# A change to a kernel

A Trainium2 kernel in raw Bass. Each change is traced through the code before it is run; then its result is given, and at the end why.

## The inputs

From the reference program:

~~~python
D_MODEL = 1024
BATCH = 1
SEQ = 4096
DEPTH = 1
CHUNK = 64
N_MIXERS = 4
HEAD_DIM = 64
W_MIX = D_MODEL
N_HEADS = W_MIX // HEAD_DIM
N_KV_HEADS = 4
KV_W = N_KV_HEADS * HEAD_DIM
SWA_WINDOW = 128
SWA_PREV_CHUNKS = SWA_WINDOW // CHUNK - 1
CHUNK_PREV = 8
REL_CLIP = 128
CONV_WIDTH = 3
N_MEM = 256
MEM_HEADS = 4
MEM_HEAD_DIM = 128
MEM_W = MEM_HEADS * MEM_HEAD_DIM
BRANCH_W = W_MIX + MEM_W
DECAY_LORA = 64
ICLR_LORA = 64
RWKV_HEADS = N_HEADS
RWKV_HEAD_DIM = HEAD_DIM
GN_EPS = 64e-5
NORM_EPS = 1e-6
NEG_INF = -1e30
P_A = 3 * W_MIX
P_B = W_MIX + 2 * KV_W
P_C = 3 * W_MIX
P_D = 3 * W_MIX + DECAY_LORA + ICLR_LORA
P_MIX = (P_A, P_B, P_C, P_D)
kernel_name = 'interleaved_chunk_causal_hybrid_trunk'
_drawn_inputs = setup_inputs
def setup_inputs(seed: int = 0) -> dict:
    key = jax.random.key(seed)
    ks = jax.random.split(key, 26)
    f32 = jnp.float32
    def nrm(k, shape, scale):
        return jax.random.normal(k, shape, f32) * scale
    n_a, n_b, n_c, n_d = _n_of(0), _n_of(1), _n_of(2), _n_of(3)
    extra = BRANCH_W + MEM_W
    return {
        'x': nrm(ks[0], (BATCH, SEQ, D_MODEL), 1.0),
        'mem': nrm(ks[1], (BATCH, N_MEM, D_MODEL), 1.0),
        'pre_norm': 1.0 + nrm(ks[2], (DEPTH, D_MODEL), 0.1),
        'post_norm': 1.0 + nrm(ks[3], (DEPTH, D_MODEL), 0.1),
        'mem_norm': 1.0 + nrm(ks[4], (DEPTH, D_MODEL), 0.1),
        'w_mem_kv': nrm(ks[5], (DEPTH, D_MODEL, 2 * MEM_W), D_MODEL ** -0.5),
        'w_out': nrm(ks[6], (DEPTH, BRANCH_W, D_MODEL), BRANCH_W ** -0.5),
        'w_in_a': nrm(ks[7], (n_a, D_MODEL, P_A + extra), D_MODEL ** -0.5),
        'conv_a': nrm(ks[8], (n_a, CONV_WIDTH, W_MIX), CONV_WIDTH ** -0.5),
        'w_in_b': nrm(ks[9], (n_b, D_MODEL, P_B + extra), D_MODEL ** -0.5),
        'sinks_b': nrm(ks[10], (n_b, N_HEADS), 1.0),
        'w_in_c': nrm(ks[11], (n_c, D_MODEL, P_C + extra), D_MODEL ** -0.5),
        'relbias_c': nrm(ks[12], (n_c, N_HEADS, 2 * REL_CLIP + 1), 0.5),
        'w_in_d': nrm(ks[13], (n_d, D_MODEL, P_D + extra), D_MODEL ** -0.5),
        'mu_d': jax.random.uniform(ks[14], (n_d, P_D), f32, 0.0, 1.0),
        'w0_d': jax.random.uniform(ks[15], (n_d, W_MIX), f32, -2.0, 4.0),
        'w2_d': nrm(ks[16], (n_d, DECAY_LORA, W_MIX), DECAY_LORA ** -0.5),
        'a0_d': nrm(ks[17], (n_d, W_MIX), 0.5),
        'a2_d': nrm(ks[18], (n_d, ICLR_LORA, W_MIX), ICLR_LORA ** -0.5),
        'kk_d': 0.85 + nrm(ks[19], (n_d, W_MIX), 0.1),
        'ka_d': 1.0 + nrm(ks[20], (n_d, W_MIX), 0.1),
        'rk_d': nrm(ks[21], (n_d, W_MIX), 0.1),
        'lnw_d': 1.0 + nrm(ks[22], (n_d, W_MIX), 0.1),
        'lnb_d': nrm(ks[23], (n_d, W_MIX), 0.02),
    }
def setup_inputs(seed=0):
    import zlib
    import numpy as np
    out = dict(_drawn_inputs(seed))
    spreads = {}
    factors = {'mem_norm': 7.083}
    for name, (base, spread) in spreads.items():
        noise = np.random.default_rng([zlib.crc32(name.encode()), seed]).standard_normal(out[name].shape)
        drawn = base * np.exp(spread * noise) if base else spread * noise
        out[name] = __import__('jax').numpy.asarray(drawn.astype(out[name].dtype))
    for name, factor in factors.items():
        out[name] = (out[name] * factor).astype(out[name].dtype)
    return out
~~~

## The kernel

This version passes the check below. Parts that the changes do not touch are left out, as marked.

~~~python
from contextlib import ExitStack
import concourse.bass as bass
from concourse import mybir
P = 128
D = 1024
SEQ = 4096
TILE = 512
NT = SEQ // TILE
SUB = TILE // P
KT = D // P
CH = D // P
CONV = 3
HALO = CONV - 1
MH = 4
HD = 128
NM = 256
MT = NM // P
# ... lines 18 to 23 stand in the diff
PAIR_BLOCKS = 2 * HEAD_BLOCKS
IN_BLOCKS = MH * HEAD_BLOCKS
OUT_BLOCKS = BT * D // BLOCK
TILE_BLOCKS = IN_BLOCKS + OUT_BLOCKS
AHEAD = 3
RAW = 2
RING = AHEAD + 1
# ... lines 31 to 39 stand in the diff
    ALU = mybir.AluOpType
    ACT = mybir.ActivationFunctionType
    AX = mybir.AxisListType
    ds = bass.ds
    with ExitStack() as ctx:
        def sb(name, shape, dt=f32):
            return ctx.enter_context(nc.sbuf_tensor(name, [P] + list(shape), dt))
        def sem(name):
            return ctx.enter_context(nc.semaphore(name))
        w_raw = sb("w_raw", [RAW, BLOCK])
        w_hi = sb("w_hi", [RING, BLOCK], f32r)
        w_lo = sb("w_lo", [RING, BLOCK], f32r)
        h_hi = sb("h_hi", [KT, TILE], f32r)
        h_lo = sb("h_lo", [KT, TILE], f32r)
        g_hi = sb("g_hi", [BT, TILE], f32r)
        g_lo = sb("g_lo", [BT, TILE], f32r)
        k_hi = sb("k_hi", [MH, NM], f32r)
        k_lo = sb("k_lo", [MH, NM], f32r)
        v_hi = sb("v_hi", [MT, MH * HD], f32r)
        v_lo = sb("v_lo", [MT, MH * HD], f32r)
        vh_hi = sb("vh_hi", [MT, HD], f32r)
        vh_lo = sb("vh_lo", [MT, HD], f32r)
        q_hi = sb("q_hi", [TILE], f32r)
# ... lines 63 to 87 stand in the diff
        yrs = sb("yrs", [SUB])
        rmax = sb("rmax", [SUB])
        nmax = sb("nmax", [SUB])
        rsum = sb("rsum", [SUB])
        rinv = sb("rinv", [SUB])
        psum = ctx.enter_context(nc.psum_tensor("banks", [P, 8, HALF], f32))
# ... lines 94 to 118 stand in the diff
        q_hi_done = sem("q_hi_done")
        q_lo_done = sem("q_lo_done")
# ... lines 121 to 126 left out
        turned_done = sem("turned_done")
        pt_hi_done = sem("pt_hi_done")
        pt_lo_done = sem("pt_lo_done")
        pv_done = sem("pv_done")
        c_done = sem("c_done")
        halo_in = sem("halo_in")
        z_done = sem("z_done")
# ... lines 134 to 137 left out
        b_used = sem("b_used")
        silu_done = sem("silu_done")
        gated = sem("gated")
        g_hi_done = sem("g_hi_done")
        g_lo_done = sem("g_lo_done")
        y_left_done = sem("y_left_done")
        y_right_done = sem("y_right_done")
        ysq_done = sem("ysq_done")
# ... lines 146 to 148 left out
        y_scaled = sem("y_scaled")
        y_final = sem("y_final")
        block = ctx.enter_context(nc.Block())
        def per_tile(i):
            return len(range(i, SUB, RES))
        def flat(ap):
            return ap.rearrange("p a b -> p (a b)")
        @block.sync
# ... lines 157 to 162 stand in the diff
                load(m, m % RAW, blocks[m])
            with sp.Fori(0, NT) as t:
                with sp.Fori(0, TILE_BLOCKS // RAW) as pair:
                    for i in range(RAW):
                        m = NKV + t * TILE_BLOCKS + pair * RAW + i
                        sp.wait_ge(w_lo_done, m - RAW + 1)
                        src = blocks[ds(NKV + pair * RAW + i, 1), :, :].rearrange("a p n -> p (a n)")
# ... lines 170 to 187 stand in the diff
                pool.dma_start(x_res[:, s % RES, :], x[ds((t * SUB + s) * P, P), :]).then_inc(x_res_dma[s % RES], 16)
            def tile(t, more):
# ... lines 190 to 199 stand in the diff
                    pool.dma_start(out[ds((t * SUB + s) * P, P), :], x_res[:, s % RES, :]).then_inc(out_dma[s % RES], 16)
                    if s + RES < SUB:
                        pool.wait_ge(out_dma[s], (t * 2 + 1) * 16)
                        pool.sem_inc(pool_passed, 1)
# ... lines 204 to 210 stand in the diff
        @block.scalar
        def _(act):
            def hi_of(m_half, m, slot):
# ... lines 214 to 257 stand in the diff
            def head_step(t, hp, i):
                h = t * MH + hp * 2 + i
                j = h * 2
                n = NKV + t * TILE_BLOCKS + hp * PAIR_BLOCKS + i * HEAD_BLOCKS
                half = NKV // 2 + t * (TILE_BLOCKS // 2) + hp * (PAIR_BLOCKS // 2) + i * (HEAD_BLOCKS // 2)
                def ahead(p):
                    a = i * HEAD_BLOCKS + p + AHEAD
# ... lines 265 to 271 stand in the diff
                def hi_of_gated(item, dst):
                    act.wait_ge(gated, CREDIT + h * 3 + item + 1)
                    nc.scalar.activation(dst, mix[:], ACT.Copy).then_inc(g_hi_done, 1)
                ahead(Q)
                came(Q)
                nc.scalar.activation(q_hi[:], psum[:, 0, :], ACT.Copy).then_inc(q_hi_done, 1)
                ahead(C0)
                came(C0)
                act.wait_ge(z_done, CREDIT + j)
# ... lines 281 to 286 stand in the diff
                for s in range(SUB):
# ... lines 288 to 334 stand in the diff
                        act.wait_ge(y_right_done, t * (SUB - 1) + s + 1)
# ... lines 336 to 342 stand in the diff
            with act.Fori(0, NT - 1) as t:
                with act.Fori(0, MH // 2) as hp:
# ... lines 345 to 347 left out
            with act.Fori(0, MH // 2) as hp:
                for i in range(2):
                    head_step(NT - 1, hp, i)
            out_step(NT - 1, False)
        @block.vector
        def _(dve):
            def lo_of(m, slot):
# ... lines 355 to 397 stand in the diff
                def ahead(p):
                    a = i * HEAD_BLOCKS + p + AHEAD
                    lo_of(n + p + AHEAD, a % RING)
                def came(p):
                    dve.wait_ge(blocks_done, n + p + 1)
                def make_z(p, jj):
                    j = h * 2 + jj
                    own = hp * 4 + i * 2 + jj
                    halo = flat(z_halo[:, ds(own, 1), :])
                    dve.wait_ge(b_used, CREDIT + j)
                    nc.vector.tensor_scalar(z[:, 0:HALO], halo, 1.0, None, ALU.mult).then_inc(halo_in, 1)
                    came(p)
                    dve.wait_ge(c_done, j + 1)
                    nc.vector.tensor_tensor(z[:, HALO:], psum[:, 2, :], c_sb[:], ALU.mult).then_inc(z_done, 1)
                    dve.wait_ge(halo_in, j + 1)
                    dve.wait_ge(z_done, CREDIT + j + 1)
                    nc.vector.tensor_scalar(halo, z[:, TILE:TILE + HALO], 1.0, None, ALU.mult).then_inc(halo_out, 1)
                def convolve(p, jj):
# ... lines 416 to 418 left out
                    dve.wait_ge(g_lo_done, CREDIT + h * 3 + jj)
                    nc.vector.tensor_scalar(mix[:], z[:, 2:2 + TILE], w[:, 2:3], None, ALU.mult).then_inc(tap2_done, 1)
                    dve.wait_ge(tap2_done, j + 1)
                    nc.vector.scalar_tensor_tensor(out=mix[:], in0=z[:, 1:1 + TILE], scalar=w[:, 1:2], in1=mix[:],
                                                   op0=ALU.mult, op1=ALU.add).then_inc(tap1_done, 1)
                    dve.wait_ge(tap1_done, j + 1)
                    nc.vector.scalar_tensor_tensor(out=mix[:], in0=z[:, 0:TILE], scalar=w[:, 0:1], in1=mix[:],
                                                   op0=ALU.mult, op1=ALU.add).then_inc(tap0_done, 1)
                    came(p)
                    dve.wait_ge(tap0_done, j + 1)
                    nc.vector.tensor_tensor(mix[:], psum[:, 3, :], mix[:], ALU.mult).then_inc(b_used, 1)
                def gate_it(item, silu_n, src, at):
                    dve.wait_ge(silu_done, silu_n)
                    nc.vector.tensor_tensor(mix[:], src, silu[:], ALU.mult).then_inc(gated, 1)
                    dve.wait_ge(g_hi_done, h * 3 + item + 1)
                    nc.vector.tensor_tensor(flat(g_lo[:, ds(at, 1), :]), mix[:],
                                            flat(g_hi[:, ds(at, 1), :]).bitcast(f32), ALU.subtract).then_inc(g_lo_done, 1)
                ahead(Q)
                dve.wait_ge(q_hi_done, h + 1)
                nc.vector.tensor_tensor(q_lo[:], psum[:, 0, :], q_hi[:].bitcast(f32), ALU.subtract).then_inc(q_lo_done, 1)
                ahead(C0)
                for src, dst in ((v_hi, vh_hi), (v_lo, vh_lo)):
                    nc.vector.tensor_scalar(dst[:], src[:, :, ds((hp * 2 + i) * HD, HD)].bitcast(f32), 1.0, None,
# ... lines 442 to 452 stand in the diff
                dve.wait_ge(rinv_done, h + 1)
# ... lines 454 to 469 stand in the diff
                gate_it(1, CREDIT + h * 3 + 2, mix[:], hp * 4 + i * 2 + 1)
                ahead(MG)
                dve.wait_ge(pv_done, h + 1)
                dve.wait_ge(g_lo_done, CREDIT + h * 3 + 2)
# ... lines 474 to 515 stand in the diff
                        head_step(t, hp, i)
                out_step(t, True)
            with dve.Fori(0, MH // 2) as hp:
                for i in range(2):
                    head_step(NT - 1, hp, i)
            out_step(NT - 1, False)
        @block.tensor
        def _(pe):
            def product(dst, left, right, first, last):
                (a, b), (c, d) = left, right
# ... lines 526 to 549 stand in the diff
                    pe.wait_ge(kv_lo_done, MT)
                for kk in range(2):
                    k = (m - MH) * 2 + kk
                    for a in range(MT):
                        rows = [u[:, k, a * P:(a + 1) * P] for u in (g_hi, g_lo)]
                        w = [u[:, m % RING, kk * HALF:(kk + 1) * HALF] for u in (w_hi, w_lo)]
# ... lines 556 to 562 stand in the diff
                n = NKV + t * TILE_BLOCKS + hp * PAIR_BLOCKS + i * HEAD_BLOCKS
                def project(p, bank):
                    slot = (i * HEAD_BLOCKS + p) % RING
                    pe.wait_ge(w_lo_done, n + p + 1)
                    for k in range(KT):
# ... lines 568 to 578 stand in the diff
                head = hp * 2 + i
                keys = [flat(a[:, ds(head, 1), :]) for a in (k_hi, k_lo)]
# ... lines 581 to 615 stand in the diff
                    if not right:
                        step = t * MH + (b if b < MH else MH - 1)
                        pe.wait_ge(g_lo_done, CREDIT + step * 3 + (2 if b < MH else 3))
                    for kk in range(2):
                        k = 2 * b + kk
# ... lines 621 to 643 stand in the diff
                        head_step(t, hp, i)
                out_step(t, True)
            with pe.Fori(0, MH // 2) as hp:
                for i in range(2):
                    head_step(NT - 1, hp, i)
            out_step(NT - 1, False)
def kernel(**inputs):
# ... lines 651 to 662 left out
    order += [wide_block(w_kv, k, MH * HD) for k in range(0, KT, 2)]
    for h in range(MH):
        order.append(proj_block(w_in, q_col + h * P))
        for j in (2 * h, 2 * h + 1):
            order += [proj_block(w_in, col + j * P) for col in (c_col, u_col, b_col, gate_col)]
# ... lines 668 to 681 stand in the diff
    nc = bacc.Bacc("TRN2", target_bir_lowering=False, num_devices=1)
    arrays, args = {}, []
    for name, a in ins.items():
        arrays[f"in_{name}"] = np.ascontiguousarray(a)
# ... lines 686 to 690 left out
~~~

## The check

Each version is built for the chip and then run in the instruction-level simulator with its race detector on. The run must end, and the outputs must be finite and agree with the reference within bounds. A version can fail by a data race, a semaphore race, a deadlock, NaN or inf, wrong values, a read of memory that it has not written, or a refusal by the build. The simulator fills memory that was never written with NaN and refuses most reads of bytes that still belong to an earlier tile.

## Change 1, to the kernel above

~~~diff
--- before.py
+++ after.py
@@ -18,6 +18,8 @@
 BR = D + MH * HD
 BT = BR // P
 HALF = 512
+PAIRS = KT // 2
+MPAIRS = 2
 BLOCK = 1024
 NKV = 2 * MH * HD * D // (P * BLOCK)
 HEAD_BLOCKS = 2 + 2 * 4
@@ -31,9 +33,9 @@
 RES = 3
 EPS = 1e-6
 SCALE = HD ** -0.5
-CREDIT = 1
+CREDIT = 2
 Q, C0, U0, B0, G0, C1, U1, B1, G1, MG = range(HEAD_BLOCKS)
-def trunk(nc, x, mem, pre_g, post_g, mem_g, conv, blocks, out):
+def trunk(nc, x, x_t, mem, in_gains, post_g, conv, blocks, out):
     f32 = mybir.dt.float32
     f32r = mybir.dt.float32r
     bf16 = mybir.dt.bfloat16
@@ -63,25 +65,26 @@
         q_lo = sb("q_lo", [TILE], f32r)
         pt_hi = sb("pt_hi", [MT, TILE], f32r)
         pt_lo = sb("pt_lo", [MT, TILE], f32r)
-        x_in = sb("x_in", [SUB, D])
+        x_in = sb("x_in", [KT, TILE])
         x_res = sb("x_res", [RES, D])
-        pre_gain = sb("pre_gain", [D])
+        mem_in = x_res[:, 0:2, :].rearrange("p a (k m) -> p (a k) m", m=NM)
+        gains = sb("gains", [2, KT])
         post_gain = sb("post_gain", [D])
         y_left = sb("y_left", [SUB, HALF])
         probs = y_left[:, 0:2, :].rearrange("p a (b m) -> p (a b) m", b=2)
-        mem_gain = y_left[:, 2:4, :].rearrange("p a b -> p (a b)")
+        squares = y_left[:].rearrange("p a b -> p (a b)")
+        sq_sum = sb("sq_sum", [2 * TILE])
+        rs_all = sb("rs_all", [TILE])
+        ones = sb("ones", [P])
         conv_w = sb("conv_w", [CH, CONV])
         z_halo = sb("z_halo", [CH, HALO])
         z = sb("z", [HALO + TILE])
         c_sb = sb("c_sb", [TILE])
         mix = sb("mix", [TILE])
         silu = sb("silu", [TILE])
-        junk = sb("junk", [D], bf16)
+        junk = sb("junk", [HALF], bf16)
         ident = sb("ident", [P])
         eps = sb("eps", [1])
-        sq = sb("sq", [SUB])
-        sd = sb("sd", [SUB])
-        rs = sb("rs", [SUB])
         ysq = sb("ysq", [2, SUB])
         yss = sb("yss", [SUB])
         ysd = sb("ysd", [SUB])
@@ -94,25 +97,27 @@
         scores = psum[:, 4:6, :].rearrange("p a (b m) -> p (a b) m", b=2)
         probs_t = psum[:, 6:8, :]
         mem_o = psum[:, 4, :]
-        def turned(s):
-            return psum[:, 4 + 2 * (s % 2):6 + 2 * (s % 2), :].rearrange("p a (b n) -> p (a b) n", b=4)
+        token_sums = psum[:, 5, :]
         w_in_dma = [sem(f"w_in_dma{i}") for i in range(RAW)]
-        x_in_dma = [sem(f"x_in_dma{i}") for i in range(SUB)]
+        x_in_dma = sem("x_in_dma")
         x_res_dma = [sem(f"x_res_dma{i}") for i in range(RES)]
         out_dma = [sem(f"out_dma{i}") for i in range(RES)]
-        gain_dma = sem("gain_dma")
+        mem_dma = sem("mem_dma")
+        gains_dma = sem("gains_dma")
+        post_dma = sem("post_dma")
         consts_set = sem("consts_set")
         pool_passed = sem("pool_passed")
         w_hi_done = sem("w_hi_done")
         w_lo_done = sem("w_lo_done")
         blocks_done = sem("blocks_done")
         sq_done = sem("sq_done")
+        sq_added = sem("sq_added")
+        sums_done = sem("sums_done")
         sd_done = sem("sd_done")
         rs_done = sem("rs_done")
-        rows_normed = sem("rows_normed")
-        rows_turned = sem("rows_turned")
-        rows_hi = sem("rows_hi")
-        rows_lo = sem("rows_lo")
+        normed = sem("normed")
+        h_hi_done = sem("h_hi_done")
+        h_lo_done = sem("h_lo_done")
         kv_hi_done = sem("kv_hi_done")
         kv_lo_done = sem("kv_lo_done")
         vh_done = sem("vh_done")
@@ -157,6 +162,7 @@
         def _(sp):
             def load(m, slot, src):
                 sp.dma_start(w_raw[:, slot, :], src).then_inc(w_in_dma[slot], 16)
+            sp.dma_start(mem_in, mem).then_inc(mem_dma, 16)
             for m in range(NKV):
                 if m >= RAW:
                     sp.wait_ge(w_lo_done, m - RAW + 1)
@@ -170,18 +176,15 @@
                         load(m, i, src)
         @block.gpsimd
         def _(pool):
-            pool.dma_start(x_res[:, 0, :], mem[0:P, :]).then_inc(x_res_dma[0], 16)
-            pool.dma_start(x_res[:, 1, :], mem[P:2 * P, :]).then_inc(x_res_dma[1], 16)
-            pool.dma_start(mem_gain, mem_g).then_inc(gain_dma, 16)
-            for s in range(SUB):
-                pool.dma_start(x_in[:, s, :], x[s * P:(s + 1) * P, :]).then_inc(x_in_dma[s], 16)
-            pool.dma_start(pre_gain[:], pre_g).then_inc(gain_dma, 16)
-            pool.dma_start(post_gain[:], post_g).then_inc(gain_dma, 16)
-            pool.dma_start(conv_w[:], conv).then_inc(gain_dma, 16)
-            pool.memset(ident[:], 0.0).then_inc(consts_set, 1)
+            pool.dma_start(gains[:], in_gains).then_inc(gains_dma, 16)
+            pool.dma_start(x_in[:], x_t[0]).then_inc(x_in_dma, 16)
+            pool.dma_start(conv_w[:], conv).then_inc(post_dma, 16)
+            pool.dma_start(post_gain[:], post_g).then_inc(post_dma, 16)
+            pool.memset(ones[:], 1.0).then_inc(consts_set, 1)
             pool.memset(eps[:], EPS).then_inc(consts_set, 1)
             pool.memset(z_halo[:], 0.0).then_inc(consts_set, 1)
-            pool.wait_ge(consts_set, 3)
+            pool.memset(ident[:], 0.0).then_inc(consts_set, 1)
+            pool.wait_ge(consts_set, 4)
             pool.affine_select(out=ident[:], in_=ident[:], compare_op=ALU.not_equal, fill=1.0, base=0,
                                pattern=[[-1, P]], channel_multiplier=1).then_inc(consts_set, 1)
             def load_residual(t, s):
@@ -190,10 +193,9 @@
                 for s in range(RES):
                     load_residual(t, s)
                 if more:
-                    for s in range(SUB):
-                        pool.wait_ge(rows_turned, MT + t * SUB + s + 1)
-                        pool.sem_inc(pool_passed, 1)
-                        pool.dma_start(x_in[:, s, :], x[ds(((t + 1) * SUB + s) * P, P), :]).then_inc(x_in_dma[s], 16)
+                    pool.wait_ge(h_lo_done, MPAIRS + (t + 1) * PAIRS)
+                    pool.sem_inc(pool_passed, 1)
+                    pool.dma_start(x_in[:], x_t[ds(t + 1, 1)].rearrange("a p k n -> p (a k) n")).then_inc(x_in_dma, 16)
                 for s in range(SUB):
                     pool.wait_ge(y_final, CREDIT + t * SUB + s + 1)
                     pool.sem_inc(pool_passed, 1)
@@ -204,7 +206,7 @@
                         load_residual(t, s + RES)
                 for i in range(RES):
                     pool.wait_ge(out_dma[i], (t + 1) * per_tile(i) * 16)
-            pool.wait_ge(rows_turned, MT)
+            pool.wait_ge(h_lo_done, MPAIRS)
             with pool.Fori(0, NT - 1) as t:
                 tile(t, True)
             tile(NT - 1, False)
@@ -214,44 +216,43 @@
                 act.wait_ge(w_in_dma[slot % RAW], (m_half + 1) * 16)
                 act.wait_ge(blocks_done, m - RING + 1)
                 nc.scalar.activation(w_hi[:, slot, :], w_raw[:, slot % RAW, :], ACT.Copy).then_inc(w_hi_done, 1)
-            def rows_hi_of(r, s, dst):
-                act.wait_ge(rows_turned, r + 1)
-                nc.scalar.activation(dst, turned(s), ACT.Copy).then_inc(rows_hi, 1)
+            def square(which, src):
+                act.wait_ge(sq_added, which)
+                nc.scalar.activation(squares, flat(src), ACT.Square).then_inc(sq_done, 1)
+            def root(nth, dst, src):
+                act.wait_ge(sums_done, nth)
+                nc.scalar.activation(dst, src, ACT.Sqrt, scale=1.0 / D, bias=eps[:]).then_inc(sd_done, 1)
+            def hi_of_pair(tile, a):
+                act.wait_ge(normed, (tile + 1) * KT + 2 * a + 2)
+                nc.scalar.activation(h_hi[:, 2 * a:2 * a + 2, :], x_in[:, 2 * a:2 * a + 2, :], ACT.Copy).then_inc(h_hi_done, 1)
+            def first_hi(m):
+                act.wait_ge(w_in_dma[m % RAW], (m // RAW + 1) * 16)
+                if m >= RING:
+                    act.wait_ge(blocks_done, m - RING + 1)
+                nc.scalar.activation(w_hi[:, m % RING, :], w_raw[:, m % RAW, :], ACT.Copy).then_inc(w_hi_done, 1)
             act.sem_inc(silu_done, CREDIT)
-            act.wait_ge(consts_set, 4)
-            sq_n = 0
-            for s in range(MT):
-                act.wait_ge(x_res_dma[s], 16)
-                if sq_n:
-                    act.wait_ge(sq_done, sq_n)
-                nc.scalar.activation(junk[:], x_res[:, s, :], ACT.Square, accum_out=sq[:, s:s + 1]).then_inc(sq_done, 1)
-                sq_n += 1
-            act.wait_ge(sq_done, sq_n)
-            nc.scalar.activation(sd[:, 0:MT], sq[:, 0:MT], ACT.Sqrt, scale=1.0 / D, bias=eps[:]).then_inc(sd_done, 1)
+            act.wait_ge(mem_dma, 16)
+            nc.scalar.activation(squares, flat(mem_in), ACT.Square).then_inc(sq_done, 1)
+            act.wait_ge(consts_set, 5)
+            root(1, rs_all[:, 0:NM], token_sums[:, 0:NM])
             for m in range(AHEAD):
-                act.wait_ge(w_in_dma[m % RAW], (m // RAW + 1) * 16)
-                nc.scalar.activation(w_hi[:, m, :], w_raw[:, m % RAW, :], ACT.Copy).then_inc(w_hi_done, 1)
-            for s in range(MT):
-                rows_hi_of(s, s, g_hi[:, 0:KT, s * P:(s + 1) * P])
-            act.wait_ge(rs_done, 1)
-            for s in range(SUB):
-                act.wait_ge(x_in_dma[s], 16)
-                act.wait_ge(sq_done, sq_n)
-                nc.scalar.activation(junk[:], x_in[:, s, :], ACT.Square, accum_out=sq[:, s:s + 1]).then_inc(sq_done, 1)
-                sq_n += 1
-            act.wait_ge(sq_done, sq_n)
-            nc.scalar.activation(sd[:], sq[:], ACT.Sqrt, scale=1.0 / D, bias=eps[:]).then_inc(sd_done, 1)
-            for s in range(SUB):
-                rows_hi_of(MT + s, s, h_hi[:, :, s * P:(s + 1) * P])
+                first_hi(m)
+            for a in range(MPAIRS):
+                ks = slice(a * KT // 2, (a + 1) * KT // 2)
+                act.wait_ge(normed, (a + 1) * KT // 2)
+                nc.scalar.activation(g_hi[:, ks, 0:NM], mem_in[:, ks, :], ACT.Copy).then_inc(h_hi_done, 1)
+            act.wait_ge(x_in_dma, 16)
+            square(3, x_in[:, 0:KT // 2, :])
+            square(4, x_in[:, KT // 2:, :])
             for m in range(NKV):
-                n = m + AHEAD
-                act.wait_ge(w_in_dma[n % RAW], (n // RAW + 1) * 16)
-                if n >= RING:
-                    act.wait_ge(blocks_done, n - RING + 1)
-                nc.scalar.activation(w_hi[:, n % RING, :], w_raw[:, n % RAW, :], ACT.Copy).then_inc(w_hi_done, 1)
+                first_hi(m + AHEAD)
                 if 1 <= m <= MH:
                     act.wait_ge(blocks_done, m)
                     nc.scalar.activation(k_hi[:, m - 1, :], psum[:, m - 1, 0:NM], ACT.Copy).then_inc(kv_hi_done, 1)
+                if m == MH - 1:
+                    root(2, rs_all[:], token_sums)
+                if m >= MH:
+                    hi_of_pair(0, m - MH)
             act.wait_ge(blocks_done, NKV)
             for m in range(MT):
                 nc.scalar.activation(v_hi[:, m, :], psum[:, m, :], ACT.Copy).then_inc(kv_hi_done, 1)
@@ -265,7 +266,7 @@
                     hi_of(half + (p + AHEAD) // 2, n + p + AHEAD, a % RING)
                 def came(p):
                     act.wait_ge(blocks_done, n + p + 1)
-                def gate(p, bank, jj, item):
+                def gate(p, bank, item):
                     came(p)
                     act.wait_ge(gated, CREDIT + h * 3 + item)
                     nc.scalar.activation(silu[:], psum[:, bank, :], ACT.Silu).then_inc(silu_done, 1)
@@ -281,6 +282,7 @@
                 nc.scalar.activation(c_sb[:], psum[:, 1, :], ACT.Copy).then_inc(c_done, 1)
                 ahead(U0)
                 ahead(B0)
+                ahead(G0)
                 act.wait_ge(nmax_done, h + 1)
                 if i == 0:
                     act.wait_ge(y_final, CREDIT + t * SUB)
@@ -288,47 +290,45 @@
                     op = nc.scalar.activation(probs[:, s, :], scores[:, s, :], ACT.Exp, scale=SCALE,
                                               bias=nmax[:, s:s + 1], accum_out=rsum[:, s:s + 1])
                     op.then_inc(exp_done, 1)
-                ahead(G0)
-                gate(G0, 0, 0, 0)
+                gate(G0, 0, 0)
                 ahead(C1)
-                act.wait_ge(turned_done, h + 1)
-                nc.scalar.activation(flat(pt_hi[:]), flat(probs_t), ACT.Copy).then_inc(pt_hi_done, 1)
                 hi_of_gated(0, flat(g_hi[:, ds(hp * 4 + i * 2, 1), :]))
                 came(C1)
                 act.wait_ge(z_done, CREDIT + j + 1)
                 nc.scalar.activation(c_sb[:], psum[:, 1, :], ACT.Copy).then_inc(c_done, 1)
                 ahead(U1)
                 ahead(B1)
+                act.wait_ge(turned_done, h + 1)
+                nc.scalar.activation(flat(pt_hi[:]), flat(probs_t), ACT.Copy).then_inc(pt_hi_done, 1)
                 ahead(G1)
-                gate(G1, 0, 1, 1)
+                gate(G1, 0, 1)
                 ahead(MG)
                 hi_of_gated(1, flat(g_hi[:, ds(hp * 4 + i * 2 + 1, 1), :]))
-                gate(MG, 1, 2, 2)
+                gate(MG, 3, 2)
                 hi_of_gated(2, flat(g_hi[:, ds(hp * 2 + i + CH, 1), :]))
             def out_step(t, more):
                 n = NKV + t * TILE_BLOCKS + IN_BLOCKS
                 half = NKV // 2 + t * (TILE_BLOCKS // 2) + IN_BLOCKS // 2
-                r = MT + (t + 1) * SUB
-                if more:
-                    for s in range(SUB):
-                        act.wait_ge(x_in_dma[s], (t + 2) * 16)
-                        act.wait_ge(sq_done, r + s)
-                        nc.scalar.activation(junk[:], x_in[:, s, :], ACT.Square, accum_out=sq[:, s:s + 1]).then_inc(sq_done, 1)
-                    act.wait_ge(sq_done, r + SUB)
-                    nc.scalar.activation(sd[:], sq[:], ACT.Sqrt, scale=1.0 / D, bias=eps[:]).then_inc(sd_done, 1)
+                nth = t + 1
                 for p in range(OUT_BLOCKS):
                     if more or p + AHEAD < OUT_BLOCKS:
                         hi_of(half + (p + AHEAD) // 2, n + p + AHEAD, (p + AHEAD) % RING)
-                    if more and 2 <= p < 2 + SUB:
-                        s = p - 2
-                        rows_hi_of(r + s, s, h_hi[:, :, s * P:(s + 1) * P])
+                    if more and p == 0:
+                        act.wait_ge(x_in_dma, (nth + 1) * 16)
+                        act.wait_ge(turned_done, (t + 1) * MH)
+                        square(3 + nth * 4, x_in[:, 0:KT // 2, :])
+                    if more and p == 1:
+                        square(4 + nth * 4, x_in[:, KT // 2:, :])
+                    if more and p == 4:
+                        root(nth + 2, rs_all[:], token_sums)
+                    if more and 5 <= p < 5 + PAIRS:
+                        hi_of_pair(nth, p - 5)
                     if p == OUT_BLOCKS // 2:
                         act.wait_ge(blocks_done, n + p)
                         for s in range(SUB):
-                            nc.scalar.activation(y_left[:, s, :], psum[:, s, :], ACT.Copy).then_inc(y_left_done, 1)
-                        for s in range(SUB):
-                            act.wait_ge(ysq_done, t * 2 * SUB + s) if s else None
-                            nc.scalar.activation(junk[:, 0:HALF], psum[:, s, :], ACT.Square,
+                            if s:
+                                act.wait_ge(ysq_done, t * 2 * SUB + s)
+                            nc.scalar.activation(junk[:], psum[:, s, :], ACT.Square,
                                                  accum_out=ysq[:, 0, s:s + 1]).then_inc(ysq_done, 1)
                 for s in range(SUB):
                     if s < SUB - 1:
@@ -336,7 +336,7 @@
                     else:
                         act.wait_ge(blocks_done, n + OUT_BLOCKS)
                     act.wait_ge(ysq_done, t * 2 * SUB + SUB + s)
-                    nc.scalar.activation(junk[:, 0:HALF], psum[:, 4 + s, :], ACT.Square,
+                    nc.scalar.activation(junk[:], psum[:, 4 + s, :], ACT.Square,
                                          accum_out=ysq[:, 1, s:s + 1]).then_inc(ysq_done, 1)
                 act.wait_ge(yss_done, t + 1)
                 nc.scalar.activation(ysd[:], yss[:], ACT.Sqrt, scale=1.0 / D, bias=eps[:]).then_inc(ysd_done, 1)
@@ -355,43 +355,69 @@
                 dve.wait_ge(w_hi_done, m + 1)
                 nc.vector.tensor_tensor(w_lo[:, slot, :], w_raw[:, slot % RAW, :], w_hi[:, slot, :].bitcast(f32),
                                         ALU.subtract).then_inc(w_lo_done, 1)
-            def rows_lo_of(r, s, hi, lo):
-                dve.wait_ge(rows_hi, r + 1)
-                nc.vector.tensor_tensor(lo, turned(s), hi.bitcast(f32), ALU.subtract).then_inc(rows_lo, 1)
-            def norm_rows(s, rows, gain):
-                nc.vector.scalar_tensor_tensor(out=rows, in0=rows, scalar=rs[:, s:s + 1], in1=gain,
-                                               op0=ALU.mult, op1=ALU.mult).then_inc(rows_normed, 1)
+            def inverse(nth, n):
+                dve.wait_ge(sd_done, nth)
+                nc.vector.reciprocal(rs_all[:, 0:n], rs_all[:, 0:n]).then_inc(rs_done, 1)
+                dve.wait_ge(rs_done, nth)
+            def norm(rows, k, which, n):
+                nc.vector.scalar_tensor_tensor(out=rows[:, k, :], in0=rows[:, k, :], scalar=gains[:, which, k:k + 1],
+                                               in1=rs_all[:, 0:n], op0=ALU.mult, op1=ALU.mult).then_inc(normed, 1)
+            def lo_of_pair(tile, a):
+                dve.wait_ge(h_hi_done, MPAIRS + tile * PAIRS + a + 1)
+                ks = slice(2 * a, 2 * a + 2)
+                nc.vector.tensor_tensor(h_lo[:, ks, :], x_in[:, ks, :], h_hi[:, ks, :].bitcast(f32),
+                                        ALU.subtract).then_inc(h_lo_done, 1)
+            def add_squares(tile, half):
+                before = 3 + tile * 4
+                dve.wait_ge(sq_done, 1 + tile * 2 + half + 1)
+                if not half:
+                    dve.wait_ge(sq_added, before)
+                    nc.vector.tensor_tensor(sq_sum[:], squares[:, 0:2 * TILE], squares[:, 2 * TILE:], ALU.add).then_inc(sq_added, 1)
+                    return
+                for i in range(2):
+                    dve.wait_ge(sq_added, before + 1 + i)
+                    nc.vector.tensor_tensor(sq_sum[:], squares[:, i * 2 * TILE:(i + 1) * 2 * TILE], sq_sum[:],
+                                            ALU.add).then_inc(sq_added, 1)
+                dve.wait_ge(sq_added, before + 3)
+                nc.vector.tensor_tensor(sq_sum[:, 0:TILE], sq_sum[:, 0:TILE], sq_sum[:, TILE:], ALU.add).then_inc(sq_added, 1)
             for credited in (z_done, b_used, gated, g_lo_done, y_final):
                 dve.sem_inc(credited, CREDIT)
-            dve.wait_ge(sd_done, 1)
-            nc.vector.reciprocal(rs[:, 0:MT], sd[:, 0:MT]).then_inc(rs_done, 1)
-            dve.wait_ge(gain_dma, 64)
-            dve.wait_ge(rs_done, 1)
-            for s in range(MT):
-                norm_rows(s, x_res[:, s, :], mem_gain)
+            dve.wait_ge(sq_done, 1)
+            nc.vector.tensor_tensor(sq_sum[:], squares[:, 0:4 * NM], squares[:, 4 * NM:], ALU.add).then_inc(sq_added, 1)
+            for i, n in ((1, 2 * NM), (2, NM)):
+                dve.wait_ge(sq_added, i)
+                nc.vector.tensor_tensor(sq_sum[:, 0:n], sq_sum[:, 0:n], sq_sum[:, n:2 * n], ALU.add).then_inc(sq_added, 1)
+            dve.wait_ge(gains_dma, 16)
+            inverse(1, NM)
+            for k in range(KT):
+                norm(mem_in, k, 1, NM)
             for m in range(AHEAD):
                 lo_of(m, m)
-            for s in range(MT):
-                rows_lo_of(s, s, g_hi[:, 0:KT, s * P:(s + 1) * P], g_lo[:, 0:KT, s * P:(s + 1) * P])
-            dve.wait_ge(sd_done, 2)
-            dve.wait_ge(rows_normed, MT)
-            nc.vector.reciprocal(rs[:], sd[:]).then_inc(rs_done, 1)
-            dve.wait_ge(rs_done, 2)
-            for s in range(SUB):
-                norm_rows(s, x_in[:, s, :], pre_gain[:])
-            for s in range(SUB):
-                rows_lo_of(MT + s, s, h_hi[:, :, s * P:(s + 1) * P], h_lo[:, :, s * P:(s + 1) * P])
+            for a in range(MPAIRS):
+                ks = slice(a * KT // 2, (a + 1) * KT // 2)
+                dve.wait_ge(h_hi_done, a + 1)
+                nc.vector.tensor_tensor(g_lo[:, ks, 0:NM], mem_in[:, ks, :], g_hi[:, ks, 0:NM].bitcast(f32),
+                                        ALU.subtract).then_inc(h_lo_done, 1)
+            add_squares(0, 0)
+            add_squares(0, 1)
             for m in range(NKV):
                 lo_of(m + AHEAD, (m + AHEAD) % RING)
                 if 1 <= m <= MH:
                     dve.wait_ge(kv_hi_done, m)
                     nc.vector.tensor_tensor(k_lo[:, m - 1, :], psum[:, m - 1, 0:NM], k_hi[:, m - 1, :].bitcast(f32),
                                             ALU.subtract).then_inc(kv_lo_done, 1)
+                if m == MH - 1:
+                    inverse(2, TILE)
+                if m >= MH:
+                    for k in (2 * (m - MH), 2 * (m - MH) + 1):
+                        norm(x_in, k, 0, TILE)
+                    lo_of_pair(0, m - MH)
             for m in range(MT):
                 dve.wait_ge(kv_hi_done, MH + m + 1)
                 nc.vector.tensor_tensor(v_lo[:, m, :], psum[:, m, :], v_hi[:, m, :].bitcast(f32),
                                         ALU.subtract).then_inc(kv_lo_done, 1)
             dve.wait_ge(kv_lo_done, MH + MT)
+            dve.wait_ge(post_dma, 32)
             def head_step(t, hp, i):
                 h = t * MH + hp * 2 + i
                 n = NKV + t * TILE_BLOCKS + hp * PAIR_BLOCKS + i * HEAD_BLOCKS
@@ -442,11 +468,12 @@
                                             ALU.mult).then_inc(vh_done, 1)
                 ahead(U0)
                 make_z(U0, 0)
+                ahead(B0)
                 dve.wait_ge(scores_done, h + 1)
                 nc.vector.tensor_reduce(rmax[:], scores, AX.X, ALU.max).then_inc(rmax_done, 1)
                 dve.wait_ge(rmax_done, h + 1)
                 nc.vector.tensor_scalar(nmax[:], rmax[:], -SCALE, None, ALU.mult).then_inc(nmax_done, 1)
-                ahead(B0)
+                ahead(G0)
                 convolve(B0, 0)
                 dve.wait_ge(exp_done, (h + 1) * SUB)
                 nc.vector.reciprocal(rinv[:], rsum[:]).then_inc(rinv_done, 1)
@@ -454,16 +481,15 @@
                 for s in range(SUB):
                     nc.vector.tensor_scalar(probs[:, s, :], probs[:, s, :], rinv[:, s:s + 1], None,
                                             ALU.mult).then_inc(probs_done, 1)
-                ahead(G0)
+                ahead(C1)
                 dve.wait_ge(b_used, CREDIT + h * 2 + 1)
                 gate_it(0, CREDIT + h * 3 + 1, mix[:], hp * 4 + i * 2)
-                ahead(C1)
+                ahead(U1)
+                make_z(U1, 1)
+                ahead(B1)
                 dve.wait_ge(pt_hi_done, h + 1)
                 nc.vector.tensor_tensor(flat(pt_lo[:]), flat(probs_t), flat(pt_hi[:]).bitcast(f32),
                                         ALU.subtract).then_inc(pt_lo_done, 1)
-                ahead(U1)
-                make_z(U1, 1)
-                ahead(B1)
                 convolve(B1, 1)
                 ahead(G1)
                 dve.wait_ge(b_used, CREDIT + h * 2 + 2)
@@ -474,42 +500,40 @@
                 gate_it(2, CREDIT + h * 3 + 3, mem_o, hp * 2 + i + CH)
             def out_step(t, more):
                 n = NKV + t * TILE_BLOCKS + IN_BLOCKS
-                r = MT + (t + 1) * SUB
+                nth = t + 1
                 for p in range(OUT_BLOCKS):
                     if more or p + AHEAD < OUT_BLOCKS:
                         lo_of(n + p + AHEAD, (p + AHEAD) % RING)
-                    if more and p == 0:
-                        dve.wait_ge(sd_done, t + 3)
-                        nc.vector.reciprocal(rs[:], sd[:]).then_inc(rs_done, 1)
-                        dve.wait_ge(rs_done, t + 3)
                     if more and p < 2:
-                        for s in (2 * p, 2 * p + 1):
-                            norm_rows(s, x_in[:, s, :], pre_gain[:])
-                    if more and 2 <= p < 2 + SUB:
-                        s = p - 2
-                        rows_lo_of(r + s, s, h_hi[:, :, s * P:(s + 1) * P], h_lo[:, :, s * P:(s + 1) * P])
+                        add_squares(nth, p)
+                    if more and p == 4:
+                        inverse(nth + 2, TILE)
+                    if more and 5 <= p < 5 + PAIRS:
+                        for k in (2 * (p - 5), 2 * (p - 5) + 1):
+                            norm(x_in, k, 0, TILE)
+                        lo_of_pair(nth, p - 5)
+                    if p == OUT_BLOCKS // 2:
+                        dve.wait_ge(blocks_done, n + p)
+                        for s in range(SUB):
+                            nc.vector.tensor_tensor(y_left[:, s, :], psum[:, s, :], post_gain[:, 0:HALF],
+                                                    ALU.mult).then_inc(y_left_done, 1)
                 dve.wait_ge(ysq_done, (t + 1) * 2 * SUB)
                 nc.vector.tensor_tensor(yss[:], ysq[:, 0, :], ysq[:, 1, :], ALU.add).then_inc(yss_done, 1)
                 dve.wait_ge(ysd_done, t + 1)
                 nc.vector.reciprocal(yrs[:], ysd[:]).then_inc(yrs_done, 1)
                 dve.wait_ge(yrs_done, t + 1)
-                def scale_y(s):
-                    for half, src in ((0, y_left[:, s, :]), (1, psum[:, 4 + s, :])):
-                        nc.vector.scalar_tensor_tensor(
-                            out=src, in0=src, scalar=yrs[:, s:s + 1], in1=post_gain[:, half * HALF:(half + 1) * HALF],
-                            op0=ALU.mult, op1=ALU.mult).then_inc(y_scaled, 1)
-                def add_x(s):
+                for s in range(SUB):
                     i = s % RES
-                    before = 1 if i < MT else 0
-                    dve.wait_ge(x_res_dma[i], (before + t * per_tile(i) + s // RES + 1) * 16)
-                    for half, src in ((0, y_left[:, s, :]), (1, psum[:, 4 + s, :])):
-                        dve.wait_ge(y_scaled, (t * SUB + s) * 2 + half + 1)
-                        cols = x_res[:, i, half * HALF:(half + 1) * HALF]
-                        op = nc.vector.tensor_tensor(cols, src, cols, ALU.add)
-                    op.then_inc(y_final, 1)
-                for s in range(SUB):
-                    scale_y(s)
-                    add_x(s)
+                    left, right = x_res[:, i, 0:HALF], x_res[:, i, HALF:]
+                    y_right = psum[:, 4 + s, :]
+                    nc.vector.scalar_tensor_tensor(out=y_right, in0=y_right, scalar=yrs[:, s:s + 1],
+                                                   in1=post_gain[:, HALF:], op0=ALU.mult, op1=ALU.mult).then_inc(y_scaled, 1)
+                    dve.wait_ge(x_res_dma[i], (t * per_tile(i) + s // RES + 1) * 16)
+                    dve.wait_ge(y_left_done, t * SUB + s + 1)
+                    nc.vector.scalar_tensor_tensor(out=left, in0=y_left[:, s, :], scalar=yrs[:, s:s + 1], in1=left,
+                                                   op0=ALU.mult, op1=ALU.add)
+                    dve.wait_ge(y_scaled, t * SUB + s + 1)
+                    nc.vector.tensor_tensor(right, y_right, right, ALU.add).then_inc(y_final, 1)
             with dve.Fori(0, NT - 1) as t:
                 with dve.Fori(0, MH // 2) as hp:
                     for i in range(2):
@@ -526,24 +550,19 @@
                 nc.tensor.matmul(dst, a, c, start=first, stop=False)
                 nc.tensor.matmul(dst, a, d, start=False, stop=False)
                 return nc.tensor.matmul(dst, b, c, start=False, stop=last)
-            def turn_rows(s, rows):
-                for k in range(KT):
-                    op = nc.tensor.transpose(turned(s)[:, k, :], rows[:, k * P:(k + 1) * P], ident[:])
-                op.then_inc(rows_turned, 1)
-            pe.wait_ge(consts_set, 4)
-            for s in range(MT):
-                pe.wait_ge(rows_normed, s + 1)
-                turn_rows(s, x_res[:, s, :])
-            for s in range(SUB):
-                pe.wait_ge(rows_normed, MT + s + 1)
-                pe.wait_ge(rows_lo, s + 1)
-                turn_rows(s, x_in[:, s, :])
+            def sum_tokens(n, count):
+                pe.wait_ge(sq_added, count)
+                nc.tensor.matmul(token_sums[:, 0:n], ones[:], sq_sum[:, 0:n], start=True, stop=True).then_inc(sums_done, 1)
+            pe.wait_ge(consts_set, 5)
+            sum_tokens(NM, 3)
+            pe.wait_ge(h_lo_done, MPAIRS)
             for m in range(MH):
                 pe.wait_ge(w_lo_done, m + 1)
                 for k in range(KT):
                     w = [a[:, m % RING, k * P:(k + 1) * P] for a in (w_hi, w_lo)]
                     op = product(psum[:, m, 0:NM], w, [a[:, k, 0:NM] for a in (g_hi, g_lo)], k == 0, k == KT - 1)
                 op.then_inc(blocks_done, 1)
+            sum_tokens(TILE, 3 + 4)
             for m in range(MH, NKV):
                 pe.wait_ge(w_lo_done, m + 1)
                 if m == MH:
@@ -556,7 +575,7 @@
                         op = product(psum[:, a, :], rows, w, k == 0, k == KT - 1)
                 op.then_inc(blocks_done, 1)
             pe.wait_ge(kv_lo_done, MH + MT)
-            pe.wait_ge(rows_lo, MT + SUB)
+            pe.wait_ge(h_lo_done, MPAIRS + PAIRS)
             def head_step(t, hp, i):
                 h = t * MH + hp * 2 + i
                 j = h * 2
@@ -568,11 +587,13 @@
                         w = [a[:, slot, k * P:(k + 1) * P] for a in (w_hi, w_lo)]
                         op = product(psum[:, bank, :], w, [a[:, k, :] for a in (h_hi, h_lo)], k == 0, k == KT - 1)
                     op.then_inc(blocks_done, 1)
-                pe.wait_ge(silu_done, CREDIT + h * 3)
+                pe.wait_ge(silu_done, CREDIT + h * 3 - 1)
                 project(Q, 0)
                 project(C0, 1)
                 pe.wait_ge(z_done, CREDIT + j)
                 project(U0, 2)
+                pe.wait_ge(silu_done, CREDIT + h * 3)
+                project(B0, 3)
                 pe.wait_ge(q_lo_done, h + 1)
                 pe.wait_ge(g_lo_done, CREDIT + h * 3)
                 pe.wait_ge(y_final, CREDIT + t * SUB)
@@ -581,35 +602,33 @@
                 for s in range(SUB):
                     op = product(scores[:, s, :], [a[:, s * P:(s + 1) * P] for a in (q_hi, q_lo)], keys, True, True)
                 op.then_inc(scores_done, 1)
-                pe.wait_ge(b_used, CREDIT + j)
-                project(B0, 3)
                 project(G0, 0)
+                pe.wait_ge(c_done, j + 1)
+                project(C1, 1)
+                pe.wait_ge(z_done, CREDIT + j + 1)
+                project(U1, 2)
                 pe.wait_ge(probs_done, (h + 1) * SUB)
                 for s in range(SUB):
                     for a in range(MT):
                         op = nc.tensor.transpose(probs_t[:, a, s * P:(s + 1) * P], probs[:, s, a * P:(a + 1) * P], ident[:])
                 op.then_inc(turned_done, 1)
-                pe.wait_ge(c_done, j + 1)
-                project(C1, 1)
-                pe.wait_ge(z_done, CREDIT + j + 1)
-                project(U1, 2)
+                pe.wait_ge(b_used, CREDIT + j + 1)
+                project(B1, 3)
+                pe.wait_ge(silu_done, CREDIT + h * 3 + 1)
+                project(G1, 0)
                 pe.wait_ge(pt_lo_done, h + 1)
                 pe.wait_ge(vh_done, (h + 1) * 2)
                 for a in range(MT):
                     op = product(mem_o, [u[:, a, :] for u in (vh_hi, vh_lo)], [u[:, a, :] for u in (pt_hi, pt_lo)],
                                  a == 0, a == MT - 1)
                 op.then_inc(pv_done, 1)
-                pe.wait_ge(b_used, CREDIT + j + 1)
-                project(B1, 3)
-                pe.wait_ge(silu_done, CREDIT + h * 3 + 1)
-                project(G1, 0)
-                pe.wait_ge(c_done, j + 2)
-                project(MG, 1)
+                pe.wait_ge(b_used, CREDIT + j + 2)
+                project(MG, 3)
             def out_step(t, more):
                 n = NKV + t * TILE_BLOCKS + IN_BLOCKS
-                r = MT + (t + 1) * SUB
-                pe.wait_ge(silu_done, CREDIT + (t + 1) * MH * 3)
-                pe.wait_ge(b_used, CREDIT + (t + 1) * CH)
+                nth = t + 1
+                pe.wait_ge(silu_done, CREDIT + (t + 1) * MH * 3 - 1)
+                pe.wait_ge(z_done, CREDIT + (t + 1) * CH)
                 for p in range(OUT_BLOCKS):
                     right, b = divmod(p, OUT_BLOCKS // 2)
                     pe.wait_ge(w_lo_done, n + p + 1)
@@ -621,23 +640,20 @@
                         for s in range(SUB):
                             g = [a[:, k, s * P:(s + 1) * P] for a in (g_hi, g_lo)]
                             w = [a[:, p % RING, kk * HALF:(kk + 1) * HALF] for a in (w_hi, w_lo)]
-                            if p == OUT_BLOCKS // 2 and kk == 0 and more:
-                                if s % 2 == 0:
-                                    pe.wait_ge(rows_lo, r + 3 + s // 2)
+                            if k == 0 and not right and s == SUB - 1:
+                                pe.wait_ge(silu_done, CREDIT + (t + 1) * MH * 3)
+                            if k == 0 and right and s == 1 and more:
+                                pe.wait_ge(sd_done, nth + 2)
                             op = product(psum[:, 4 * right + s, :], g, w, k == 0, k == BT - 1)
                             if right and k == BT - 1 and s < SUB - 1:
                                 op.then_inc(y_right_done, 1)
                     op.then_inc(blocks_done, 1)
-                    if more and 1 <= p <= SUB:
-                        s = p - 1
-                        pe.wait_ge(rows_normed, r + s + 1)
-                        if s < 2:
-                            pe.wait_ge(g_lo_done, CREDIT + (t + 1) * MH * 3)
-                        else:
-                            pe.wait_ge(rows_lo, r + s - 1)
-                        turn_rows(s, x_in[:, s, :])
+                    if more and p == 3:
+                        sum_tokens(TILE, 3 + (nth + 1) * 4)
                 pe.wait_ge(y_left_done, (t + 1) * SUB)
                 pe.wait_ge(ysq_done, t * 2 * SUB + SUB)
+                if more:
+                    pe.wait_ge(h_lo_done, MPAIRS + (nth + 1) * PAIRS)
             with pe.Fori(0, NT - 1) as t:
                 with pe.Fori(0, MH // 2) as hp:
                     for i in range(2):
@@ -668,14 +684,12 @@
         order.append(proj_block(w_in, gate_col + D + h * P))
     for col in (0, HALF):
         order += [wide_block(w_out, k, col) for k in range(0, BT, 2)]
-    def on_all(row):
-        return np.repeat(np.asarray(row).reshape(1, D), P, axis=0)
     ins = {
         "x": np.asarray(inputs["x"])[0],
-        "mem": np.asarray(inputs["mem"])[0],
-        "pre_g": on_all(inputs["pre_norm"]),
-        "post_g": on_all(inputs["post_norm"]),
-        "mem_g": on_all(inputs["mem_norm"]),
+        "x_t": np.asarray(inputs["x"])[0].reshape(NT, TILE, KT, P).transpose(0, 3, 2, 1),
+        "mem": np.asarray(inputs["mem"])[0].reshape(NM, KT, P).transpose(2, 1, 0),
+        "in_gains": np.stack([np.asarray(inputs[g])[0].reshape(KT, P).T for g in ("pre_norm", "mem_norm")], axis=1),
+        "post_g": np.repeat(np.asarray(inputs["post_norm"]).reshape(1, D), P, axis=0),
         "conv": np.asarray(inputs["conv_a"])[0].reshape(CONV, CH, P).transpose(2, 1, 0),
         "blocks": np.stack(order),
     }
~~~

### Trace

1. The diff, in order.
- Constants: `PAIRS`=4, `MPAIRS`=2, `CREDIT` 1→2; new `trunk` signature.
- Buffers: `x_in` is channel-major [8,512]; `mem_in` views `x_res` slots 0,1; `squares` views all of `y_left`; `gains`, `sq_sum`, `rs_all`, `ones` are new; `junk` is halved.
- PSUM and semaphores: `token_sums` is bank 5; new `mem_dma`, `gains_dma`, `post_dma`, `sq_added`, `sums_done`, `normed`, `h_hi_done`, `h_lo_done`.
- Sync and gpsimd: memory load, gains, one `x_in` load per tile.
- Scalar: squares, roots, hi halves; `y_left` copies removed; MG gate reads bank 3.
- Vector: square sums, reciprocal, norm, lo halves; writes `y_left`; new final sums.
- Tensor: ones matmul replaces transposes; projections reordered; new waits in `out_step`.
- Host: `x_t`, transposed `mem`, `in_gains`.

2. Space, in bytes per partition. `w_raw` 8192, `w_hi`/`w_lo` 32768, h 32768, g 49152, k 8192, v 8192, vh 2048, q 4096, pt 8192 give 153600. `x_in` 16384, `x_res` 12288, `gains` 64, `post_gain` 4096, `y_left` 8192 give 194624. `sq_sum` 4096, `rs_all` 2048, `ones` 512, `conv_w` 96, `z_halo` 64, `z` 2056 give 203496. `c_sb`, `mix`, `silu` 6144, `junk` 1024, `ident` 512 and about 148 small bytes give 211324. About 208 KiB (about 212,800) is usable, so it fits with about 1,500 bytes left.

3. Layouts. `x_t` is [NT,P,KT,TILE], `mem` [P,KT,NM], `in_gains` [P,2,KT] with pre first. `norm(mem_in, k, 1, NM)` and `norm(x_in, k, 0, TILE)` pick the right gain. Memory squares are 8·256=2048 and fold 2048→1024→512→256. A tile half is 4·512=2048 and `sq_sum` holds 1024. All shapes agree.

4. Square counters. Memory adds bring `sq_added` to 3. `square(3, ...)` passes, `add_squares(0,0)` needs `sq_done` 2 and makes 4; `square(4, ...)` passes; the second half makes 5, 6, 7. `sum_tokens(TILE, 3 + 4)` matches. For t=0 in `out_step`, nth=1: `square(7)`, `sq_done` 4 and 5, sum at 11. For t=6, nth=7: `square(31)`, sum at 35. Is `sq_sum` overwritten while the matmul reads it? Vector's `inverse` has waited on `sd_done`, which follows `sums_done`, before the next adds.

5. Prologue. `mem_in` is overwritten by residual loads only after `pool.wait_ge(h_lo_done, MPAIRS)`; both lo subtractions follow `h_hi_done`, so both engines have read it. `z_halo`, `eps` and `ones` come under `consts_set` 5, and Vector inherits that through `sd_done` 1. At m=3 Scalar's `root(2)` needs the sum after K block 4, whose `w_lo` comes from the m=0 trip; no cycle. At m=4..7, `normed` thresholds 10,12,14,16 and `h_hi_done` 3..6 are reached.

6. Heads, h=0. Does the weaker `CREDIT + h * 3 - 1` expose bank 0? At h=1 it asks 4, meaning two silus, so G1 has been read. Bank 3 still holds MG until `CREDIT + h * 3`, waited before `project(B0, 3)`. Bank 1 lost the `c_done, j + 2` wait. `b_used, CREDIT + j + 2` before MG comes from Vector after `make_z(U1, 1)` waited for that `c_done`, so the next C0 is ordered.

7. Deadlock over the weight ring. Scalar's `ahead(G0)` (block 7) needs B0 finished, now before the nmax wait. B0 on Tensor precedes the scores and needs only the previous MG silu and `w_lo` 3. Vector's `ahead(G0)` follows that hi copy. Scalar's `ahead(B1)` needs U1, which precedes the transposes; `ahead(G1)` needs B1, which needs `b_used` of B0. MG needs convolve B1, which needs only `pt_hi_done`. Heads 1, 2 and the last repeat this with +10 blocks; nothing waits in a ring.

8. `out_step` banks. `z_done` frees banks 1 and 2, the silu count frees 0, and the s=3 wait frees bank 3. Bank 5 for `token_sums` was read as scores before `probs_done`. Its root is covered by `sd_done, nth + 2` before the first right write at s=1: t=0 asks 3, after two earlier roots. The `x_in` reload waits h_lo 6 for t=0, 30 for t=6.

9. `y_left` aliasing. `square` at p=0 waits `turned_done` (t+1)·4, so `probs` has been read; the previous tile's final reads are before `y_final`, waited at i==0. Vector overwrites it at p=6 after its own square adds. The un-incremented left op precedes the right op that raises `y_final`; VectorE is stated to be strict FIFO, so the output load follows both.

10. Residual counts: slot 0 takes 16 and 32 in tile 0; `t * per_tile(i) + s // RES + 1` gives 1 and 2. The memory no longer counts there.

11. Who reads banks 0..3 at p=6? Scalar: `act.wait_ge(blocks_done, n + p)`, then `activation(junk[:], psum[:, s, :], ACT.Square, ...)`, s=0..3. Vector: `dve.wait_ge(blocks_done, n + p)`, then `tensor_tensor(y_left[:, s, :], psum[:, s, :], post_gain...)`, s=0..3. Formerly Scalar did both the copies and the squares. Is there an ordering now? Scalar waits between squares only on `ysq_done`, its own; Vector waits on nothing between trips. `y_left_done` is waited by Tensor and late by Vector, not by Scalar. Both start on bank 0 from the same event and walk the same banks, all partitions.

12. Is a pair of reads a conflict? The Trainium skill's PSUM page says no two of the three engines may touch one bank and quadrant at once, with ScalarE read against VectorE read measured to raise `PSUM_COLLISION` and return wrong data. Every other shared read has an order: `q_hi_done`, `pt_hi_done`, `nmax_done`, `kv_hi_done`, `ysq_done`. This pair alone has none. Whether the simulator's detector counts two reads is not printed.

13. The end of Tensor's step waits `y_left_done` and `ysq_done`, so the next tile's writes to banks 0..3 are safe.

14. Weighing: counters, rings, space and values close. The single open place is the unordered Scalar and Vector reading of banks 0..3 in the first `out_step`, which arises in every tile. The forecast is a PSUM bank conflict there, with real doubt, since a detector that ignores read pairs would let the version through.

Verdict before the run: it fails with a data race (chance of passing: 49 in 100).

### Result

The version failed with a data race.

~~~text
PsumBankConflict: PSUM bank conflict (core 0): DVE READ(banks) and the earlier Activation READ(banks) both use PSUM bank 0, partitions 0-31, and nothing orders them: the earlier instruction is Activation instruction #137 and engine DVE is only synchronized with Activation instructions through #136.
Prior Instruction I-714 : ACT Activation wait:S[blocks_done]>=R[Activation_tmp_705] out=[dt.bfloat16@junk_set:[[512, 128], [1, 512]], dt.float32@ysq_set:[[8, 128], [1, 1]]] in=[dt.float32@banks_set:[[4096, 128], [1, 512]], 0, 1, 0] func=ActivationFunctionType.Square  update:S[ysq_done]++1
Current Instruction I-1803 : DVE TensorTensor wait:S[blocks_done]>=R[DVE_tmp_1769] out=[dt.float32@y_left_set:[[2048, 128], [1, 512]]] in=[dt.float32@banks_set:[[4096, 128], [1, 512]], dt.float32@post_gain_set:[[1024, 128], [1, 512]]] op=AluOpType.mult  update:S[y_left_done]++1
~~~

## Trying a fix

Step 11 found it. I-714 is Scalar's left square raising `ysq_done`; I-1803 is Vector's `y_left` write reading bank 0. Both wait only on `blocks_done`, which does not cover #137; Vector is synchronized through #136, one short of it. Each Vector read must follow that bank's square.

~~~diff
--- before.py
+++ after.py
@@ -516,4 +516,5 @@
                         dve.wait_ge(blocks_done, n + p)
                         for s in range(SUB):
+                            dve.wait_ge(ysq_done, t * 2 * SUB + s + 1)
                             nc.vector.tensor_tensor(y_left[:, s, :], psum[:, s, :], post_gain[:, 0:HALF],
                                                     ALU.mult).then_inc(y_left_done, 1)
~~~

The left squares of tile t raise `ysq_done` to t * 8 + s + 1, so each Vector read of bank s now follows Scalar's, for all four banks. The squares need no later Vector work: the `normed` counts they depend on come before this loop, so no cycle appears. No space is added. The right banks already wait for all eight squares. The remaining risk is a second fault hidden until now in the rewritten prologue or heads. Chance of passing: 82 in 100.

The patched version passed the check.

The run confirms that this order closes the conflict; it was a simulator run, and nothing was run on a chip. The try's "must follow" is stricter than the rule, which asks only that the two reads of a bank be ordered, in either direction; the patch puts Scalar's first. The patch cures the fault and adds no more order than a bank's two readers need: Vector may read bank s while Scalar squares bank s + 1. It gives up the overlap of the two reads of one bank and takes back no part of the change. The `blocks_done` wait before the loop stays, though Scalar's own wait now implies it.

## Why change 1 failed

The deciding rule is that two engines' reads of one PSUM bank and quadrant conflict unless they are ordered. It comes from the message and the Trainium skill's PSUM page. Before the change Scalar did both the copy and the square on its own queue, which kept them apart. On a chip, overlapping reads would raise the collision error and return mostly wrong data.

The trace in hindsight. The forecast was right. Step 11 decided it, step 12 supplied the bank rule, and the message settles its doubt: the detector does count a pair of reads.

Step 7 has two false phrases. Convolve B1 "needs only `pt_hi_done`" is wrong: it also waits `g_lo_done` at CREDIT + 3h + 1 and `came(p)`. B0 "needs only the previous MG silu and `w_lo` 3" is wrong in its "only": block 3 is the right block (`project` waits `w_lo_done` n + 4), but U0 before it on Tensor's queue follows a `z_done` wait. The patched version keeps these lines and passed, so the no-deadlock finding stands.

Step 9 rests on strict FIFO for the left sum's completion; that is queue order, and the patched version keeps it. What it calls the output load is the store from `x_res` to `out`.

To carry over. When a change moves one of two reads of a PSUM bank to another engine, check that waits, direct or through other engines, order the two readers wherever they share a bank and quadrant, since a shared wait on the producing matmul orders neither against the other.
